# A change to a kernel

A Trainium2 kernel in raw Bass. Each change is traced through the code before it is run; then its result is given, and at the end why.

## The inputs

From the reference program:

~~~python
D_MODEL = 1024
BATCH = 1
SEQ = 512
DEPTH = 1
HEAD_DIM = 64
MIX_WIDTH = D_MODEL
ATTN_WIDTH = MIX_WIDTH // 2
ATTN_Q_HEADS = ATTN_WIDTH // HEAD_DIM
ATTN_KV_HEADS = 2
KV_WIDTH = ATTN_KV_HEADS * HEAD_DIM
WINDOW = 128
ATTN_BLOCK = 128
RWKV_WIDTH = MIX_WIDTH // 4
RWKV_HEADS = RWKV_WIDTH // HEAD_DIM
DECAY_LORA = 64
ICLR_LORA = 64
RWKV_LN_EPS = 64e-5
GLA_VAL_WIDTH = MIX_WIDTH // 4
GLA_HEADS = 4
GLA_VAL_DIM = GLA_VAL_WIDTH // GLA_HEADS
GLA_KEY_WIDTH = GLA_VAL_WIDTH // 2
GLA_KEY_DIM = GLA_KEY_WIDTH // GLA_HEADS
GLA_GATE_LORA = 16
GLA_GATE_NORMALIZER = 16.0
GLA_CHUNK = 64
IN_SPLITS = (ATTN_WIDTH, KV_WIDTH, KV_WIDTH, ATTN_WIDTH,
             3 * RWKV_WIDTH, RWKV_WIDTH,
             GLA_KEY_WIDTH, GLA_KEY_WIDTH, GLA_VAL_WIDTH, GLA_VAL_WIDTH)
IN_WIDTH = 2 * ATTN_WIDTH + 2 * KV_WIDTH + 4 * RWKV_WIDTH + 2 * GLA_KEY_WIDTH + 2 * GLA_VAL_WIDTH
NORM_EPS = 1e-6
DEPTH_2 = 2
N_META = 16
BLOCK_Q = 128
ROPE_THETA = 10000.0
RMS_EPS = 1e-6
def setup_inputs(seed=0):
    out = dict(first_inputs(seed))
    for name, value in second_inputs(seed + 1).items():
        if name != "x":
            out[name + "_2"] = value
    return out
def setup_inputs(seed=0):
    import zlib
    import numpy as np
    out = dict(_drawn_inputs(seed))
    spreads = {}
    factors = {'attn_sinks': 4.357,
     'rwkv_mu_w': 8.0,
     'rwkv_a0': 4.001,
     'rwkv_k_k': 5.165,
     'rwkv_k_a': 2.887,
     'rwkv_ln_w': 3.394,
     'rwkv_ln_b': 4.687,
     'gla_gk_b': 3.448,
     'gla_norm_w': 3.373,
     'da_lambda_q1_2': 8.0,
     'da_subln_2': 3.265,
     'dsa_norm_2': 4.327,
     'dsa_idx_k_norm_2': 5.623,
     'ffn_norm_2': 2.877,
     'ffn_conv_b_2': 2.923}
    for name, (base, spread) in spreads.items():
        noise = np.random.default_rng([zlib.crc32(name.encode()), seed]).standard_normal(out[name].shape)
        drawn = base * np.exp(spread * noise) if base else spread * noise
        out[name] = __import__('jax').numpy.asarray(drawn.astype(out[name].dtype))
    for name, factor in factors.items():
        out[name] = (out[name] * factor).astype(out[name].dtype)
    return out
~~~

## The kernel

This version passes the check below. Parts that the changes do not touch are left out, as marked.

~~~python
import math
from contextlib import ExitStack
import numpy as np
from concourse import mybir
P = 128
D = 1024
KT = D // P
T1 = 512
META = 16
T2 = T1 + META
HALF = T2 // 2
KEEP = META - 4
# ... lines 13 to 36 left out
N_OUT = 8
N_DA = 24
# ... lines 39 to 45 left out
S_DA = S_OUT1 + N_OUT
# ... lines 47 to 53 left out
N_SLOTS = S_DOWN1 + N_DOWN
def build(nc, ins, out_t):
# ... lines 56 to 78 left out
    psum = ctx.enter_context(nc.psum_tensor("banks", [P, 8, 512], F32))
    h = sb("h", [P, KT, T2])
    cols = sb("cols", [P, NCOL])
    ident = sb("ident", [P, P])
# ... lines 83 to 86 left out
    rs = sb("rs", [P, T2])
# ... lines 88 to 109 left out
        def take(self, *dims):
            n = int(np.prod(dims))
            v = self.base[:, self.at:self.at + n]
            self.at += n
            assert self.at <= self.size, (self.at, self.size)
            names = "abcd"[:len(dims)]
            if len(dims) == 1:
                return v
            return v.rearrange("p (" + " ".join(names) + ") -> p " + " ".join(names), **dict(zip(names[:-1], dims[:-1])))
# ... lines 119 to 185 left out
    cr.at = max(cr.at, g_end)
# ... lines 187 to 222 left out
        def take(self, name, at, dims):
            if at > self.at:
                rounded.enter_context(nc.sbuf_tensor("ahead_of_" + name, [P, at - self.at], F32))
            self.at = at + int(np.prod(dims))
            return rounded.enter_context(nc.sbuf_tensor(name, [P, *dims], F32R))
# ... lines 228 to 242 left out
    arena2 = second.enter_context(nc.sbuf_tensor("arena2", [P, ARENA2], F32))
# ... lines 244 to 251 left out
    vch = cb.take(2, T2)
    wch = vch[:, 0, :]
    pt = cb.take(2, 4 * P)
# ... lines 255 to 259 left out
    cb.at = ARENA2 - 8 * 2 * T2 - 5 * 1024
    vtok = cb.take(5, 1024)
    qz = cb.take(8, 2, T2)
    qs = qz.rearrange("p a b t -> p (a b) t")[:, 0:8, :]
    otok = arena2[:, rope_at:rope_at + 5 * D].rearrange("p (n m) -> p n m", n=5)
    cd = Carve(arena2[:, ARENA2 - 8 * T2:ARENA2], 8 * T2)
    esum = cd.take(80)
    osum = cd.take(40)
    oroot = cd.take(40)
    oeps = cd.take(40)
# ... lines 270 to 275 stand in the diff
    qlast = pt.rearrange("p a b -> p (a b)")[:, 0:8 * 32].rearrange("p (k m) -> p k m", k=8)
    last_rows_sb = pt.rearrange("p a b -> p (a b)")[:, 256:512].rearrange("p (k m) -> p k m", k=2)
    qi_sb = vtok.rearrange("p a b -> p (a b)")[:, 0:4 * T2].rearrange("p (a t) -> p a t", a=4)
    KEYS = slice(META, T2)
    LATER = slice(P, T2)
# ... lines 281 to 299 left out
    def prob(v, c):
        return prob_buf[:, v % 4, c, :]
# ... lines 302 to 320 left out
    scattered = [sem(f"scattered{i}") for i in range(2)]
    S = {n: sem(n) for n in names}
    block = ctx.enter_context(nc.Block())
    def bank(b, n=T1):
        return psum[:, b, 0:n]
    FOURTH = -1
    def first_bank(g):
# ... lines 328 to 334 stand in the diff
    THIRD = T2 // 3
    def first_norm_bank(a, n=1):
        return psum[:, a:a + n, HALF:HALF + THIRD]
    def halves(v):
        return v.rearrange("p (a b) -> p a b", a=2)
# ... lines 340 to 389 left out
    TILES = [(n, min(P, T2 - n * P)) for n in range(5)]
# ... lines 391 to 410 left out
    def idx_bank(u, c):
        n = IDX_UNITS[u][0]
        return psum[0:TILES[n][1], 6 + c, 0:keys(n) - META]
    def idx_relu(u, c):
        n = IDX_UNITS[u][0]
        return prob_more[0:TILES[n][1], u % 2 * 2 + c, 0:keys(n) - META]
# ... lines 417 to 433 stand in the diff
            return [(0, 0, slice(2 * P, 3 * P)), (1, 1, slice(0, 2 * P))]
        return [(0, n, slice(0, keys(n)))]
    def unit_sums(v, u):
        return 2 * (DA_COLS.index(DA_UNITS[v]) - (DA_UNITS[v][1] == 1) + u)
    def unit_cols(hd):
        first = DA_COLS.index((hd, 0))
# ... lines 440 to 469 left out
    def square(v, k):
        if k == 0:
            return square_sum(v)
        return prob1(1 + k % 2) if v == 2 else sq[:, k % 2, :]
    def tensor_block2(pe):
        mm = nc.tensor.matmul
        def slot(n):
            r, count = w_turn(n)
            pe.wait_ge(lo_summed[r], count)
            return [w.rearrange("p (k m) -> p k m", k=KT) for w in split_at(n)]
        ALL = ((0, HALF), (HALF, T2))
        KEPT = ((KEEP, KEEP + HALF_K), (KEEP + HALF_K, T2))
        OUTPUT = ((META, T2),)
        def both(g, w, x, j, k, first, last, parts=ALL):
# ... lines 484 to 494 left out
        def project(s0, groups, v, free, after=None, parts=ALL, between=None, parts_of=None, pair_of=lambda g: g):
            for g in groups:
                w = slot(s0 + g)
                free(g)
                for k in range(KT):
                    if g == 0:
                        pe.wait_ge(S["hn_ready"], hn_base(v) + k + 1)
                    last = both(pair_of(g), w, (hn_hi, hn_lo), k, k, k == 0, k == KT - 1, parts_of(g) if parts_of else parts)
                    if k == KT - 1:
                        last.then_inc(S["slot_used"], 1)
                    if between:
                        between(g, k)
                if g == 0:
                    norm_sum(v, parts)
                if after:
                    after(g)
# ... lines 511 to 517 stand in the diff
            last.then_inc(S["v_tr"], 1)
        def dsa_scores(v):
            p, n = DSA_UNITS[v]
            if v >= 2:
                pe.wait_ge(S["a_max"], DA_N + 2 * (v - 1))
            if p is None:
# ... lines 524 to 533 left out
        def dsa_attention():
            def transposes(v):
                p, n = DSA_UNITS[v]
                pe.wait_ge(S["a_prob"], DA_N + v + 1)
                pe.wait_ge(S["a_pt"], DA_N + v)
                if p is None:
                    for j, (_, kj) in enumerate(TILES):
                        last = nc.tensor.transpose(psum[0:kj, 4 + j // 4, j % 4 * P:(j % 4 + 1) * P], dsa_prob(v, 0)[:, j * P:j * P + kj], ident[:, :])
                else:
                    for part in dsa_maps(v):
                        for _, c, b, at in part:
                            for j in range(at.start, at.stop, P):
                                last = nc.tensor.transpose(psum[:, 4 + c, j:j + P], dsa_prob(v, c)[:, j:j + P], ident[:, :])
                last.then_inc(S["a_tr"], 1)
# ... lines 548 to 554 stand in the diff
                if p is None:
                    for j, (_, kj) in enumerate(TILES):
                        for g in range(4):
                            e = (4 * n + g) * P
                            last = mm(psum[32 * g:32 * g + 32, 6 + v % 2, 0:P], pt2[0:kj, v % 2, j // 4, j % 4 * P + 32 * g:j % 4 * P + 32 * g + 32],
                                      vtok[0:kj, j, e:e + P], start=j == 0, stop=j == 4)
                else:
                    for b, at in dsa_blocks(v):
                        o = slice(b * P, (b + 1) * P) if n == 1 else slice(0, P)
                        for j in range(b + 1):
                            for c in range(2):
                                e = p * P + 64 * c
                                last = mm(psum[64 * c:64 * c + 64, 6 + v % 2, o], vtok[:, j, e:e + 64],
                                          pt2[:, v % 2, c, at.start + j * P:at.start + (j + 1) * P], start=j == 0, stop=j == b)
                last.then_inc(S["a_pv"], 1)
            def turn_last(v):
                pe.wait_ge(S["a_o"], outputs_done(v) - 1)
                nc.tensor.transpose(psum[:, 6 + v % 2, P:2 * P], last_rows_sb[:, v % 2, :], ident[:, :]).then_inc(S["a_pv"], 1)
            N = len(DSA_UNITS)
            for v in range(N + 2):
# ... lines 575 to 578 left out
                if v >= 2:
                    values(v - 2)
                if v < N:
# ... lines 582 to 587 stand in the diff
                pe.wait_ge(S["a_exp"], v - 1)
            if hd is None:
# ... lines 590 to 596 left out
                for c in range(2):
                    last = mm(psum[:, 2 * c + 1, 4 * P - HALF:HALF], eye16b[0:16, :], causalb[0:16, 0:16], start=False, stop=True)
            else:
                for _, b, at in unit_blocks(v):
                    for c in range(2):
                        r = slice(64 * c, 64 * c + 64)
                        mm(psum[:, 2 * (v % 2) + c, at], qs[r, hd, b * P:(b + 1) * P], kz[r, hd, 0:keys(b)], start=True, stop=False)
# ... lines 604 to 662 stand in the diff
            pe.wait_ge(S["a_exp"], DA_N)
            pe.wait_ge(S["o_last"], 1)
            for k in range(KT):
                pe.wait_ge(S["o_split"], k + 1)
                for g in range(2):
                    last = both(g, w[g], (o_hi, o_lo), k, k, k == 0, k == KT - 1)
                    if k == KT - 1:
                        last.then_inc(S["slot_used"], 1)
                if k + 2 < KT:
                    output_transposes(k + 2)
        def residual(s0, base, first_free, parts=ALL, first=0):
            for g in range(first, KT):
                w = slot(s0 + g)
                if g >= 3:
                    pe.wait_ge(S["res_done"], base + g - 2)
                else:
                    first_free(g)
                for k in range(KT):
                    if g == 0:
                        pe.wait_ge(S["o_split"], base // 2 + k + 1)
                    last = both(g, w, (o_hi, o_lo), k, k, k == 0, k == KT - 1, parts)
                last.then_inc(S["slot_used"], 1)
        def residual_read(g, base):
            pe.wait_ge(S["res_done"], base + (7, 8, 6)[g])
        def ffn(i, v, s_up, s_down, base, up_parts=ALL, down_parts=ALL):
# ... lines 688 to 694 left out
            for g in range(KT - i):
                if g >= 3:
                    pe.wait_ge(S["res_done"], base + g - 2)
                else:
                    pe.wait_ge(S["u_evac"], N_UP * (i + 1))
                for part in range(3):
# ... lines 701 to 705 left out
                    last.then_inc(S["slot_used"], 1)
                    n += 1
        pe.wait_ge(S["once_act"], 1)
# ... lines 709 to 730 stand in the diff
                if k == 0:
                    pe.wait_ge(lo_summed[g], 16)
                for a, (lo, hi) in enumerate(ALL):
                    ins_ = mm(psum[:, 2 * g + a, 0:hi - lo], first_three[g][1][:, k, :], hn_hi[:, k, lo:hi], start=False, stop=last)
                if last:
                    ins_.then_inc(S["slot_used"], 1)
# ... lines 737 to 748 left out
        weight_rests(KT - 1, True)
        pe.wait_ge(S["sq_used"], KT - 1)
# ... lines 751 to 764 stand in the diff
            if g < 3:
                residual_read(g, 8)
                return
            if g == 7:
                pe.wait_ge(S["once_dve"], 9)
            g -= 3
            if g < G_QI:
                pe.wait_ge(S["once_dve"], 4)
            elif g < G_Q:
                pe.wait_ge(S["rope_read"], 8 + (g - G_QI) // 2 + 1)
            elif g < G_V:
                pe.wait_ge(S["rope_read"], 10 + (g - G_Q) // 2 + 1)
            else:
                pe.wait_ge(S["v_ch"], 8 + g + (g == N_DSA - 4) - G_V + 1)
# ... lines 779 to 782 left out
        def index_weights():
            pe.wait_ge(S["once_dve"], 2)
# ... lines 785 to 788 left out
        def index_weights_turned():
            pe.wait_ge(S["once_dve"], 6)
# ... lines 791 to 793 left out
        def index_key_folded():
            pe.wait_ge(S["once_dve"], 7)
            mm(psum[:, 7, 0:T1], fold[:, :], k_own, start=True, stop=True).then_inc(S["once_pe"], 1)
        def index_scores(g, k):
            if g == N_DSA - 1 and k == 2:
                for b in range(2):
                    pe.wait_ge(scattered[b], 128 * 9)
                pe.wait_ge(S["v_ch"], 8 + 7)
# ... lines 802 to 831 left out
        project(S_DSA, range(N_DSA), 4, dsa_free, dsa_after, between=index_scores, parts_of=dsa_parts, pair_of=dsa_pair)
# ... lines 833 to 864 left out
        r, count = w_turn(N_SLOTS - 1)
# ... lines 866 to 899 left out
            g.tensor_tensor(rope_t(i, 3), rope_t(i, 3), rope_t(i, 2), ALU.add).then_inc(S["rope_done"], 1)
# ... lines 901 to 919 left out
    def weight_high(act, n):
        if n >= N_SLOTS:
            return
        if n < S_DA:
            act.wait_ge(S["slot_used"], n - SPLIT + 1 if n >= S_SPLIT + SPLIT else S_IN1)
            act.wait_ge(*ring_loaded(n))
            nc.scalar.activation(ring_hi(n), ring_slot(n), ACT.Copy).then_inc(S["w_hi_done"], 1)
            return
        r, count = w_turn(n)
        act.wait_ge(hi_loaded[r], count)
        if n < S_DA + W_RING:
            act.wait_ge(S["slot_used"], S_DA)
        nc.scalar.activation(split_at(n)[1], split_at(n)[0].bitcast(F32), ACT.Copy, scale=-1.0).then_inc(S["w_negated"], 1)
    def act_block2(act, st):
        A = nc.scalar.activation
# ... lines 935 to 937 left out
        def ahead(n):
            weight_high(act, n + W_RING - 1)
        def norm_tile(v, k, gain):
# ... lines 941 to 945 left out
            A(square(v, k)[:, t], h[:, k, t], ACT.Square).then_inc(S["norm_sq"], 1)
# ... lines 947 to 954 left out
        def residual(v, s0, parts, base, gain=None, groups=KT):
            for g in range(groups):
                for part in range(parts):
                    ahead(s0 + parts * g + part)
                act.wait_ge(S["res_done"], base + g + 1)
                norm_tile(v, g, gain)
        def scatter(i, p, dst):
            act.wait_ge(S["rope_done"], i + 1)
            for r in range(4):
                m = 4 * p + r
                for half, src in enumerate((rope_t(i, 0), rope_t(i, 3))):
# ... lines 966 to 972 stand in the diff
            act.wait_ge(S["hd_tr"], base + j + 1)
            A(o_hi[:, j, 0:4 * P], turned(j), func, **kw).then_inc(S["o_hi"], 1)
        def last_high(layer, func=ACT.Copy, **kw):
            act.wait_ge(S["o_last_tr"], layer + 1)
            A(o_hi[:, :, 4 * P:T2], turned_last(), func, **kw).then_inc(S["o_last_hi"], 1)
        def da_exps(v):
            hd, n = DA_UNITS[v]
            act.wait_ge(S["a_max"], v + 1)
            if v >= 4:
                act.wait_ge(S["a_tr"], v - 3)
            for u, b, at in unit_blocks(v):
                for c in range(2):
                    if hd is None:
                        dst, src = halves(prob(v, c)), psum[:, 2 * c:2 * c + 2, 0:HALF]
                    else:
                        dst, src = prob(v, c)[:, at], psum[:, 2 * (v % 2) + c, at]
# ... lines 989 to 994 stand in the diff
                act.wait_ge(S["a_tr"], v + 1)
# ... lines 996 to 1004 stand in the diff
                act.wait_ge(S["a_o"], item + 1)
                if item:
                    act.wait_ge(S["hd_sum"], item)
                if hd is None:
                    A(osq[:, 4, :], otok[:, 4, 0:P], ACT.Square).then_inc(S["hd_sq"], 1)
                else:
                    A(osq[:, 0:4, :], otok[:, 0:4, hd * P:(hd + 1) * P], ACT.Square).then_inc(S["hd_sq"], 1)
            def root(batch, a, b):
                act.wait_ge(S["hd_var"], batch + 1)
                A(oroot[:, a:b], oroot[:, a:b], ACT.Sqrt).then_inc(S["hd_std"], 1)
            def high(j):
                output_high(j, 0, ACT.Identity, scale=stat2[:, 5:6])
            for v in range(DA_N):
# ... lines 1018 to 1032 stand in the diff
            p, n = DSA_UNITS[v]
            for j, part in enumerate([[(0, 0, None, slice(0, T2))]] if p is None else dsa_maps(v)):
                act.wait_ge(S["a_max"], DA_N + 2 * v + j + 1)
                for i, c, _, at in part:
# ... lines 1037 to 1039 left out
        def dsa_attention():
            def copy(v):
                p, n = DSA_UNITS[v]
                act.wait_ge(S["a_tr"], DA_N + v + 1)
                if v >= 2:
                    act.wait_ge(S["a_pv"], values_done(v - 2) - (v - 2 in LAST_AT))
                if p is None:
                    A(pt2[:, v % 2, 0, :], psum[:, 4, :], ACT.Copy)
                    A(pt2[0:16, v % 2, 1, 0:P], psum[0:16, 5, 0:P], ACT.Copy).then_inc(S["a_pt"], 1)
                else:
                    w = keys(n) + P * (n == 1)
                    A(pt2[:, v % 2, :, 0:w], psum[:, 4:6, 0:w], ACT.Copy).then_inc(S["a_pt"], 1)
            def high(first, end):
                for p in range(first, end):
                    act.wait_ge(S["a_o"], outputs_done(max(DSA_UNITS.index((p, 3)), LAST_AT[1])))
                    A(o_hi[:, p, :], oT[:, p, :], ACT.Copy).then_inc(S["o_hi"], 1)
# ... lines 1056 to 1063 left out
        def ffn(i, v, s_up):
            t = tokens(v + 1)
            def product_high(m):
                act.wait_ge(S["prod_done"], FT * i + m + 1)
                A(a_hi[:, m, t], u_c[:, (2 * m + 1) % 4, t], ACT.Copy).then_inc(S["a_hi_done"], 1)
# ... lines 1069 to 1089 left out
        for i in range(8):
            if i:
                ahead(S_DA + 2 * i)
                scatter(i - 1, (i - 1) % 4, to_plain_q if i <= 4 else to_k)
            if i == 0:
# ... lines 1095 to 1105 stand in the diff
        act.dma_start(sinT, ins["sinT"]).then_inc(S["rope_in"], 16)
        ffn(0, 3, S_UP0)
        residual(4, S_DOWN0, 3, 8, lambda k: col("dsa_norm", k))
        ahead(S_DSA)
        A(stat2[:, 6:7], ones[:, 0:1], ACT.Ln)
        act.wait_ge(S["slot_used"], S_DSA + 1)
# ... lines 1112 to 1114 left out
        act.wait_ge(S["once_dve"], 5)
        st.link(A(k_inv, k_inv, ACT.Ln, bias=eps_col))
        A(k_inv, k_inv, ACT.Exp, scale=-0.5).then_inc(S["once_act"], 1)
# ... lines 1118 to 1157 left out
    def vector_block2(ve, st):
        V = nc.vector
        def norm_tile(v, k, gain):
# ... lines 1161 to 1165 left out
            if k:
# ... lines 1167 to 1169 left out
                V.tensor_tensor(square_sum(v)[:, t], square_sum(v)[:, t], square(v, k)[:, t], ALU.add).then_inc(S["sq_used"], 1)
# ... lines 1171 to 1178 left out
        rs2 = halves(rs[:, :])
        cos2, sin2 = halves(cosT), halves(sinT)
        def rope(i, s0, g):
            ve.wait_ge(S["slot_used"], s0 + g + 2)
            if i >= 2:
                ve.wait_ge(scattered[i % 2], 128 * (i // 2))
# ... lines 1185 to 1196 left out
            V.tensor_tensor(x3, b, c, ALU.mult).then_inc(S["rope_read"], 1)
            if i >= 10:
                return
# ... lines 1200 to 1223 stand in the diff
            return V.scalar_tensor_tensor(out=out, in0=src, scalar=gain, in1=hi.bitcast(F32), op0=ALU.mult, op1=ALU.subtract)
        def output_low(j, base, gain=None):
            ve.wait_ge(S["o_hi"], base + j + 1)
# ... lines 1227 to 1230 left out
        def da_last_queries():
            for b in range(2):
                ve.wait_ge(scattered[b], 128 * 4)
            ve.wait_ge(S["zeroed"], 2)
            for par in range(2):
                last = V.tensor_copy(da_qlast[:, par:8:2, 16 * par:16 * par + 16], qs[:, par:8:2, 4 * P:T2])
            last.then_inc(S["once_dve"], 1)
        def da_soft(v):
            hd, n = DA_UNITS[v]
            ve.wait_ge(S["a_sc"], v + 1)
            if hd is None:
                V.tensor_reduce(stat[:, v % 4, 0:2], psum[:, 0:4, 0:HALF].rearrange("p (c a) t -> p c a t", c=2), AX.XY, ALU.min).then_inc(S["a_max"], 1)
            else:
                for u, b, at in unit_blocks(v):
                    last = V.tensor_reduce(stat[:, v % 4, 4 * u:4 * u + 2], psum[:, 2 * (v % 2):2 * (v % 2) + 2, at], AX.X, ALU.min)
                last.then_inc(S["a_max"], 1)
        def da_combine(v):
            hd, n = DA_UNITS[v]
            blocks = unit_blocks(v)
            s = stat[:, v % 4, 0:4 * len(blocks)].rearrange("p (u k) -> p u k", k=4)
            e = esum[:, unit_sums(v, 0):unit_sums(v, 0) + 2 * len(blocks)].rearrange("p (u c) -> p u c", c=2)
            ve.wait_ge(S["a_exp"], v + 1)
            st.link(V.reciprocal(s[:, :, 2:3], e[:, :, 1:2]))
            st.link(V.scalar_tensor_tensor(out=s[:, :, 3:4], in0=e[:, :, 0:1], scalar=nlam, in1=s[:, :, 2:3], op0=ALU.mult, op1=ALU.mult))
            for u, b, at in blocks:
                p0, p1 = (prob(v, c)[:, at] for c in range(2))
                last = V.scalar_tensor_tensor(out=p0, in0=p1, scalar=s[:, u, 3:4], in1=p0, op0=ALU.mult, op1=ALU.add)
            last.then_inc(S["a_prob"], 1)
        def da_attention():
            def out(hd):
                ve.wait_ge(S["a_pv"], DA_UNITS.index((hd, 3 if hd is not None else 4)) + 1)
                o = psum[:, item_bank(hd), :]
                if hd is None:
                    st.link(V.tensor_scalar(otok[:, 4, 0:P], o[:, 0:P], col("parity", 0), None, ALU.mult))
                    V.scalar_tensor_tensor(out=otok[:, 4, 0:P], in0=o[:, P:2 * P], scalar=col("parity", 1), in1=otok[:, 4, 0:P],
                                           op0=ALU.mult, op1=ALU.add).then_inc(S["a_o"], 1)
                else:
                    V.tensor_copy(otok[:, 0:4, hd * P:(hd + 1) * P], o.rearrange("p (n m) -> p n m", n=4)).then_inc(S["a_o"], 1)
            def square_sums(hd):
                ve.wait_ge(S["hd_sq"], DA_ITEMS.index(hd) + 1)
                if hd is None:
                    V.tensor_reduce(osum[:, LAST_COL:LAST_COL + 1], osq[:, 4:5, :], AX.X, ALU.add).then_inc(S["hd_sum"], 1)
                else:
                    V.tensor_reduce(osum[:, unit_cols(hd)], osq[:, 0:4, :], AX.X, ALU.add).then_inc(S["hd_sum"], 1)
            def variance(a, b, items):
                ve.wait_ge(S["hd_sum"], items)
                first = esum[:, 2 * a:2 * b:2]
                st.link(V.scalar_tensor_tensor(out=oeps[:, a:b], in0=first, scalar=EPS, in1=first, op0=ALU.mult, op1=ALU.mult))
                V.scalar_tensor_tensor(out=oroot[:, a:b], in0=osum[:, a:b], scalar=1.0 / P, in1=oeps[:, a:b], op0=ALU.mult, op1=ALU.add).then_inc(S["hd_var"], 1)
            def inverse(batch, a, b):
                ve.wait_ge(S["hd_std"], batch + 1)
                st.link(V.reciprocal(oroot[:, a:b], oroot[:, a:b]))
            def scale(hd):
                if hd is None:
                    V.tensor_scalar(otok[:, 4, 0:P], otok[:, 4, 0:P], oroot[:, LAST_COL:LAST_COL + 1], None, ALU.mult).then_inc(S["hd_done"], 1)
                    return
                o = otok[:, 0:4, hd * P:(hd + 1) * P]
                r = oroot[:, unit_cols(hd)].rearrange("p (n o) -> p n o", o=1)
                V.tensor_tensor(o, o, r.to_broadcast([P, 4, P]), ALU.mult).then_inc(S["hd_done"], 1)
# ... lines 1290 to 1307 stand in the diff
            scale(1)
            last_low(0, stat2[:, 5:6])
# ... lines 1310 to 1320 stand in the diff
            low(7)
        def dsa_soft(v):
            p, n = DSA_UNITS[v]
            if v >= 4:
                ve.wait_ge(S["a_tr"], DA_N + v - 3)
            ve.wait_ge(S["a_sc"], DA_N + v + 1)
# ... lines 1327 to 1336 left out
        def dsa_attention():
            def normalise(v):
                p, n = DSA_UNITS[v]
                maps = [(0, 0, None, slice(0, T2))] if p is None else [m for part in dsa_maps(v) for m in part]
                ve.wait_ge(S["a_exp"], DA_N + v + 1)
# ... lines 1342 to 1345 left out
                last.then_inc(S["a_prob"], 1)
            def out(v):
                p, n = DSA_UNITS[v]
                if p is None:
                    ve.wait_ge(S["a_pv"], values_done(v) - 1)
                    V.tensor_copy(last_rows_sb[:, v % 2, :], psum[:, 6 + v % 2, 0:P]).then_inc(S["a_o"], 1)
                else:
                    first = 0 if n == 1 else n
                    ve.wait_ge(S["a_pv"], values_done(v))
                    V.tensor_copy(oT[:, p, first * P:(n + 1) * P], psum[:, 6 + v % 2, 0:(n + 1 - first) * P]).then_inc(S["a_o"], 1)
            def out_last(v):
                n = DSA_UNITS[v][1]
                ve.wait_ge(S["a_pv"], values_done(v))
# ... lines 1359 to 1362 left out
                last.then_inc(S["a_o"], 1)
# ... lines 1364 to 1375 left out
        def residual(v, s0, parts, base, gain=None, groups=KT):
# ... lines 1377 to 1386 left out
        def ffn(i, v, s_up, s_down, base, gain=None):
# ... lines 1388 to 1395 left out
            for g in range(N_UP):
# ... lines 1397 to 1400 left out
                else:
                    V.tensor_tensor(halves(u_in[:, g % 4, KEEP + 2:T2 + 2]), kept_pair(g), halves(rs[:, KEEP:T2]), ALU.mult).then_inc(S["u_evac"], 1)
# ... lines 1403 to 1417 left out
        ve.wait_ge(S["slot_used"], S_DA)
# ... lines 1419 to 1437 left out
        st.did(V.scalar_tensor_tensor(out=cosT, in0=cosT, scalar=-0.125, in1=rs[:, :], op0=ALU.mult, op1=ALU.mult))
        st.link(V.scalar_tensor_tensor(out=sinT, in0=sinT, scalar=-0.125, in1=rs[:, :], op0=ALU.mult, op1=ALU.mult))
        for i in range(8):
            if i == 4:
                tables_times(-8.0)
            rope(i, S_DA, 2 * i)
            if i == 0:
# ... lines 1445 to 1451 stand in the diff
        norm_scale(4)
        ve.wait_ge(S["rope_in"], 80)
        ve.wait_ge(S["slot_used"], S_DSA + 1)
        V.tensor_scalar(k_own, bank(0), col("idx_norm"), col("half_sign"), ALU.mult, ALU.mult).then_inc(S["once_dve"], 1)
        st.link(V.tensor_tensor(k_rs, rs[:, KEYS], rs[:, KEYS], ALU.mult))
        scale_tables()
        ve.wait_ge(S["once_pe"], 2)
        V.scalar_tensor_tensor(out=k_inv, in0=bank(6), scalar=1.0 / P, in1=k_rs, op0=ALU.mult, op1=ALU.mult).then_inc(S["once_dve"], 1)
# ... lines 1460 to 1463 left out
        V.tensor_tensor(wch[:, LATER], psum[:, 5, 0:NL], rs[:, LATER], ALU.mult).then_inc(S["once_dve"], 1)
        ve.wait_ge(S["once_dve"], 4)
        V.tensor_tensor(k_own, k_own, k_rs, ALU.mult).then_inc(S["once_dve"], 1)
# ... lines 1467 to 1469 left out
        V.tensor_copy(ki2[:, KEYS], bank(7)).then_inc(S["once_dve"], 1)
        for n, w in TILES[1:]:
            last = V.tensor_scalar(wtok[0:w, n - 1, :], psum[0:w, 3, 8 * (n - 1):8 * n], 8.0 ** -0.5, None, ALU.mult)
        last.then_inc(S["once_dve"], 1)
        ve.wait_ge(S["once_dve"], 9)
# ... lines 1475 to 1519 left out
        def rounds_between(j):
            for r in range(taken + left * j // 6, taken + left * (j + 1) // 6):
                take_eight(r)
# ... lines 1523 to 1529 stand in the diff
                    dsa_soft(v)
            if j < 6:
                rounds_between(j)
# ... lines 1533 to 1535 left out
        last = KT - 1
        def last_residual(a):
            ve.wait_ge(S["slot_used"], N_SLOTS - 2 + a)
            V.tensor_tensor(h[:, last, END[a]], h[:, last, END[a]], psum[:, 2 * (last % 3) + a, 0:T1 // 2], ALU.add).then_inc(S["res_done"], 1)
        def final(a, tiles):
            ve.wait_ge(S["norm_std"], 7 + a)
            for k in tiles:
                if k < KT - 1:
                    ve.wait_ge(S["x_hi"], KT * 6 + k + 1)
                    V.tensor_tensor(h[:, k, END[a]], h[:, k, END[a]], rs[:, END[a]], ALU.mult).then_inc(S["final_done"], 1)
# ... lines 1546 to 1553 left out
    def _(sp):
# ... lines 1555 to 1561 left out
        def refill(n):
            if n < S_IN1 + RING1:
                sp.wait_ge(S["slot_used"], n - RING + 1)
            elif n < S_SPLIT + RING1:
                sp.wait_ge(S["slot_used"], n - RING1 + 1)
# ... lines 1567 to 1611 left out
    def _(pe):
        mm = nc.tensor.matmul
# ... lines 1614 to 1654 left out
        def in1(item, g, between=None):
# ... lines 1656 to 1739 left out
        for g in range(11, N_IN1):
            def between(k, at=8 * (g - 11)):
# ... lines 1742 to 1806 left out
        for c, at in enumerate(G_STATE_AT):
# ... lines 1808 to 1978 left out
    def _(pool):
# ... lines 1980 to 2011 left out
    def _(act):
        A = nc.scalar.activation
# ... lines 2014 to 2033 left out
        def take(item):
            if item == 1:
                act.wait_ge(S["slot_used"], S_SPLIT)
            elif item < 8 and item != 0:
                act.wait_ge(S["slot_used"], S_IN1 + item)
            elif item == 0:
                act.wait_ge(S["lora_done"], 1)
            elif item < 13:
                act.wait_ge(S["lora_done"], 2 + item - 8)
            else:
                act.wait_ge(S["slot_used"], S_IN1 + item - 6 + 1)
            return in_bank(item)
        def evac(dst, item, func=ACT.Copy, part=slice(0, P), **kw):
            return A(dst, in_bank(item)[part], func, **kw)
        def ahead(g):
            act.wait_ge(S["slot_used"], S_IN1 + g + 1)
            weight_high(act, S_IN1 + g + SPLIT)
# ... lines 2051 to 2142 left out
        A(r_dec, sg, ACT.Copy, scale=-math.exp(-0.5)).then_inc(S["r_pointwise"], 1)
# ... lines 2144 to 2224 left out
    def _(ve):
        V = nc.vector
# ... lines 2227 to 2278 left out
        V.scalar_tensor_tensor(out=norm_tmp[:, 0:T1], in0=gz, scalar=-1.0, in1=gz, op0=ALU.mult, op1=ALU.min).then_inc(S["g_absz"], 1)
        weight_low(ve, S_IN1 + 7 + SPLIT)
        ve.wait_ge(S["g_ln"], 1)
        st.link(V.scalar_tensor_tensor(out=gz, in0=gz, scalar=0.0, in1=norm_tmp[:, 0:T1], op0=ALU.min, op1=ALU.subtract))
# ... lines 2283 to 2669 left out
~~~

## The check

Each version is built for the chip and then run in the instruction-level simulator with its race detector on. The run must end, and the outputs must be finite and agree with the reference within bounds. A version can fail by a data race, a semaphore race, a deadlock, NaN or inf, wrong values, a read of memory that it has not written, or a refusal by the build. The simulator fills memory that was never written with NaN and refuses most reads of bytes that still belong to an earlier tile.

## Change 1, to the kernel above

~~~diff
--- before.py
+++ after.py
@@ -270,6 +270,7 @@
     osq = cd.take(5, P)
     da_qlast = cd.take(8, 32)
     pt_last = cd.take(P)
+    vtail = cd.take(8, 16)
     cs = Carve(arena2[:, ARENA2 - 8 * T2:ARENA2], 8 * T2)
     pt2 = cs.take(2, 2, 4 * P)
     prob_more = cs.take(4, T2)
@@ -328,7 +329,7 @@
         return 6 if g == FOURTH else 2 * (g % 3)
     def da_pair(g):
         if g >= 16:
-            return g
+            return 1 if g == 16 else FOURTH
         return FOURTH if g % 4 == 3 else g % 4
     def pair(g, parts=P):
         return psum[0:parts, first_bank(g):first_bank(g) + 2, 0:HALF]
@@ -417,17 +418,24 @@
     def turned(j):
         return psum[:, 6 + (j + 1) % 2, :]
     def turned_last():
-        return psum[:, 5, 0:P].rearrange("p (j t) -> p j t", j=8)
+        return psum[:, 4, 0:P].rearrange("p (j t) -> p j t", j=8)
     DA_COLS = [(hd, n) for hd in range(8) for n in range(4)]
-    LAST_COL = 16
+    LAST_COL = 28
     DA_COLS.insert(LAST_COL, (None, 4))
     DA_UNITS = [(hd, n) for hd, n in DA_COLS if n]
     DA_LAST = DA_UNITS.index((None, 4))
-    DA_ITEMS = [0, 1, 2, 3, None, 4, 5, 6, 7]
+    DA_ITEMS = [0, 1, 2, 3, 4, 5, 6, None, 7]
     DA_ENDS = {DA_UNITS.index((hd, 3) if hd is not None else (None, 4)): hd for hd in DA_ITEMS}
     DA_N = len(DA_UNITS)
     def item_bank(hd):
-        return 6 + DA_ITEMS.index(hd) % 2
+        return 7 if hd is None else 5
+    DA_SPACED = 3 * 7
+    def turn_bank(v):
+        return 6 if v > DA_SPACED and v % 2 == 0 else 4
+    def da_scattered(hd):
+        if hd is None:
+            return ((0, 128 * 4), (1, 128 * 4))
+        return ((hd // 2 % 2, 128 * (3 if hd < 4 else 4)),)
     def unit_blocks(v):
         hd, n = DA_UNITS[v]
         if n == 1:
@@ -511,7 +519,7 @@
         def v_transpose(j, base):
             pe.wait_ge(S["v_ch"], base + j + 1)
             if j >= 1:
-                pe.wait_ge(S["v_tok"], base + j)
+                pe.wait_ge(S["v_tok"], base + 1 + j)
             for n, w in TILES:
                 dst = psum[:, 6, n * P:(n + 1) * P] if n < 4 else psum[0:16, 7, 0:P]
                 last = nc.tensor.transpose(dst, vch[:, j % 2, n * P:n * P + w], ident[:, :])
@@ -548,7 +556,7 @@
             def values(v):
                 p, n = DSA_UNITS[v]
                 if v == 0:
-                    pe.wait_ge(S["v_tok"], 16)
+                    pe.wait_ge(S["v_tok"], 17)
                 pe.wait_ge(S["a_pt"], DA_N + v + 1)
                 if v >= 2:
                     pe.wait_ge(S["a_o"], outputs_done(v - 2))
@@ -582,6 +590,13 @@
                     transposes(v)
         def da_scores(v):
             hd, n = DA_UNITS[v]
+            if n in (1, 4):
+                for b, count in da_scattered(hd):
+                    pe.wait_ge(scattered[b], count)
+            if hd is None:
+                pe.wait_ge(S["once_dve"], 3)
+            if v == 1:
+                pe.wait_ge(S["v_ch"], 1)
             if v in (DA_LAST, DA_LAST + 1):
                 pe.wait_ge(S["a_exp"], v)
             elif v >= 2:
@@ -604,59 +619,71 @@
                     for c in range(2):
                         last = mm(psum[:, 2 * (v % 2) + c, at.stop - P:at.stop], identb[:, :], causalb[:, :], start=False, stop=True)
             last.then_inc(S["a_sc"], 1)
-        def da_attention():
-            def transposes(v):
-                hd, n = DA_UNITS[v]
-                pe.wait_ge(S["a_prob"], v + 1)
-                if v in (DA_LAST, DA_LAST + 1):
-                    pe.wait_ge(S["a_pt"], v)
-                elif v >= 2:
-                    pe.wait_ge(S["a_pt"], v - 1)
-                for j in range(n + 1 + (n == 1)):
-                    kj = TILES[j][1]
-                    o = psum[:, 4 + v % 2, j * P:(j + 1) * P] if j < 4 else psum[0:16, 5, 0:P]
-                    last = nc.tensor.transpose(o, prob(v, 0)[:, j * P:j * P + kj], ident[:, :])
-                last.then_inc(S["a_tr"], 1)
-            def values(v):
-                hd, n = DA_UNITS[v]
-                if v == 0:
-                    pe.wait_ge(S["v_tok"], 8)
-                pe.wait_ge(S["a_pt"], v + 1)
-                item = DA_ITEMS.index(hd)
-                if n in (1, 4) and item >= 2:
-                    pe.wait_ge(S["a_o"], item - 1)
-                if hd is None:
-                    for j, (_, kj) in enumerate(TILES):
-                        for g in range(4):
-                            r = slice(32 * g, 32 * g + 32)
-                            w = pt[:, v % 2, j * P + 32 * g:j * P + 32 * g + 32] if j < 4 else pt_last[0:16, r]
-                            last = mm(psum[r, item_bank(hd), 0:2 * P], w, vtok[0:kj, j, 2 * g * P:2 * (g + 1) * P], start=j == 0, stop=j == 4)
-                else:
-                    for _, b, at in unit_blocks(v):
-                        for j in range(b + 1):
-                            w = pt[:, v % 2, at.start + j * P:at.start + (j + 1) * P]
-                            last = mm(psum[:, item_bank(hd), b * P:(b + 1) * P], w, vtok[:, j, hd * P:(hd + 1) * P], start=j == 0, stop=j == b)
-                last.then_inc(S["a_pv"], 1)
-            for v in range(DA_N + 1):
-                if v + 3 < DA_N:
-                    da_scores(v + 3)
-                if v < DA_N:
-                    transposes(v)
-                if v:
-                    values(v - 1)
+        def da_transposes(v):
+            hd, n = DA_UNITS[v]
+            pe.wait_ge(S["a_prob"], v + 1)
+            pe.wait_ge(S["v_tok"], min(v // 3 + 1, 9) if v < DA_SPACED else 9)
+            if v > DA_SPACED + 1:
+                pe.wait_ge(S["a_pt"], v - 1)
+            elif v >= 1:
+                pe.wait_ge(S["a_pt"], v)
+            for j in range(n + 1 + (n == 1)):
+                kj = TILES[j][1]
+                o = psum[:, turn_bank(v), j * P:(j + 1) * P] if j < 4 else psum[0:16, 6, 0:P]
+                last = nc.tensor.transpose(o, prob(v, 0)[:, j * P:j * P + kj], ident[:, :])
+            last.then_inc(S["a_tr"], 1)
+        def da_values_of(v):
+            hd, n = DA_UNITS[v]
+            pe.wait_ge(S["a_pt"], v + 1)
+            item = DA_ITEMS.index(hd)
+            if n == 1:
+                pe.wait_ge(S["v_tok"], hd + 1)
+                if item:
+                    pe.wait_ge(S["a_o"], min(item, 7))
+            if hd is None:
+                pe.wait_ge(S["v_tok"], 9)
+                for j, (_, kj) in enumerate(TILES):
+                    for g in range(4):
+                        r = slice(32 * g, 32 * g + 32)
+                        w = pt[:, v % 2, j * P + 32 * g:j * P + 32 * g + 32] if j < 4 else pt_last[0:16, r]
+                        last = mm(psum[r, item_bank(hd), 0:2 * P], w, vtok[0:kj, j, 2 * g * P:2 * (g + 1) * P], start=j == 0, stop=j == 4)
+            else:
+                for _, b, at in unit_blocks(v):
+                    for j in range(b + 1):
+                        w = pt[:, v % 2, at.start + j * P:at.start + (j + 1) * P]
+                        last = mm(psum[:, item_bank(hd), b * P:(b + 1) * P], w, vtok[:, j, hd * P:(hd + 1) * P], start=j == 0, stop=j == b)
+            last.then_inc(S["a_pv"], 1)
+        def da_step(v):
+            if v < DA_N:
+                da_transposes(v)
+            if v:
+                da_values_of(v - 1)
+            if v + 3 < DA_N:
+                da_scores(v + 3)
+        def da_value_turned(j):
+            pe.wait_ge(S["v_ch"], j + 1)
+            if j:
+                pe.wait_ge(S["a_pt"], 3 * j)
+                pe.wait_ge(S["v_tok"], j)
+            for n in range(4):
+                last = nc.tensor.transpose(psum[:, 4, n * P:(n + 1) * P], vch[:, j % 2, n * P:(n + 1) * P], ident[:, :])
+            last.then_inc(S["v_tr"], 1)
+        def da_tails_turned():
+            pe.wait_ge(S["v_ch"], 8)
+            for j in range(8):
+                last = nc.tensor.transpose(psum[0:16, 6 + j // 4, j % 4 * P:(j % 4 + 1) * P], vtail[:, j, :], ident[:, :])
+            last.then_inc(S["v_tr"], 1)
         def output_transposes(j):
             pe.wait_ge(S["hd_done"], j + 2)
             if j >= 2:
                 pe.wait_ge(S["o_split"], j - 1)
-            elif j == 1:
-                pe.wait_ge(S["a_o"], 9)
             for n in range(4):
                 last = nc.tensor.transpose(turned(j)[:, n * P:(n + 1) * P], otok[:, n, j * P:(j + 1) * P], ident[:, :])
             last.then_inc(S["hd_tr"], 1)
         def da_output():
             pe.wait_ge(S["hd_done"], 1)
             pe.wait_ge(S["a_pt"], DA_N)
-            nc.tensor.transpose(psum[:, 5, 0:P], otok[:, 4, 0:P], ident[:, :]).then_inc(S["o_last_tr"], 1)
+            nc.tensor.transpose(psum[:, 4, 0:P], otok[:, 4, 0:P], ident[:, :]).then_inc(S["o_last_tr"], 1)
             w = [slot(S_DAO), slot(S_DAO + 1)]
             output_transposes(0)
             output_transposes(1)
@@ -709,22 +736,31 @@
         def da_free(g):
             if 4 <= g < 16:
                 pe.wait_ge(S["rope_read"], (g - 4) // 2 + 1)
-            elif 16 <= g < 19:
-                pe.wait_ge(S["rope_read"], 8 if g == 17 else 7)
-            elif g >= 19:
-                pe.wait_ge(S["v_ch"], g - 19 + 1)
+            elif 16 <= g < 18:
+                pe.wait_ge(S["rope_read"], 7 + g - 16)
+            elif g >= 18:
+                pe.wait_ge(S["v_ch"], g - 16)
+        def da_between(g, k):
+            j = g - 16
+            if j == 0 and k == 2:
+                da_scores(0)
+            if j == 1:
+                if k == 0:
+                    da_value_turned(0)
+                    da_scores(1)
+                if k == 2:
+                    da_scores(2)
+                if k in (4, 6):
+                    da_step((k - 4) // 2)
+            if j > 1 and k in (2, 5):
+                da_step(3 * j - 3 + (k == 5))
         def da_after(g):
-            if g > 16:
-                v_transpose(g - 17, 0)
-        def first_da_scores(g, k):
-            if g == N_DA - 1 and k == 1:
-                for b in range(2):
-                    pe.wait_ge(scattered[b], 128 * 4)
-                pe.wait_ge(S["v_ch"], N_DA - 2 - 16)
-                da_scores(0)
-            if g == N_DA - 1 and k == 3:
-                pe.wait_ge(S["v_ch"], N_DA - 1 - 16)
-                da_scores(1)
+            j = g - 16
+            if j >= 1:
+                da_step(3 * j - 1)
+                da_value_turned(j)
+            if j == 7:
+                da_tails_turned()
         first_three = [[w.rearrange("p (k m) -> p k m", k=KT) for w in split_at(S_DA + g)] for g in range(3)]
         def weight_rests(k, last):
             for g in range(3):
@@ -751,14 +787,13 @@
         for a in range(3):
             last = mm(first_norm_bank(a)[:, 0, :], ones[:, :], square_sum(2)[:, a * THIRD:(a + 1) * THIRD], start=True, stop=True)
         last.then_inc(S["norm_sum"], 1)
-        project(S_DA, range(3, N_DA), 2, da_free, da_after, between=first_da_scores, pair_of=da_pair)
-        da_scores(2)
-        v_transpose(7, 0)
-        pe.wait_ge(S["once_dve"], 3)
-        da_attention()
+        project(S_DA, range(3, N_DA), 2, da_free, da_after, between=da_between, pair_of=da_pair)
+        for v in range(DA_SPACED, DA_N + 1):
+            da_step(v)
         da_output()
         def da_o_free(g):
             pe.wait_ge(S["a_pt"], DA_N)
+            pe.wait_ge(S["a_o"], 9)
         residual(S_DAO, 0, da_o_free, first=2)
         ffn(0, 3, S_UP0, S_DOWN0, 8)
         def dsa_free(g):
@@ -966,7 +1001,7 @@
                     at = 64 * (m % 2) + 32 * half
                     act.dma_start(dst(m)[at:at + 32], src[32 * r:32 * r + 32, :]).then_inc(scattered[i % 2], 16)
         def to_tokens(j):
-            act.wait_ge(S["v_tr"], 8 + j + 1)
+            act.wait_ge(S["v_tr"], 9 + j + 1)
             A(vtok[:, 0:4, j * P:(j + 1) * P], psum[:, 6, :].rearrange("p (n m) -> p n m", n=4), ACT.Copy)
             A(vtok[0:16, 4, j * P:(j + 1) * P], psum[0:16, 7, 0:P], ACT.Copy).then_inc(S["v_tok"], 1)
         def output_high(j, base, func=ACT.Copy, **kw):
@@ -989,6 +1024,12 @@
                     e = unit_sums(v, u) + c
                     last = A(dst, src, ACT.Exp, bias=stat[:, v % 4, 4 * u + c:4 * u + c + 1], scale=-1.0, accum_out=esum[:, e:e + 1])
             last.then_inc(S["a_exp"], 1)
+        def da_to_tokens(j):
+            act.wait_ge(S["v_tr"], j + 1)
+            A(vtok[:, 0:4, j * P:(j + 1) * P], psum[:, 4, :].rearrange("p (n m) -> p n m", n=4), ACT.Copy).then_inc(S["v_tok"], 1)
+        def da_tails_to_tokens():
+            act.wait_ge(S["v_tr"], 9)
+            A(vtok[0:16, 4, :].rearrange("p (a m) -> p a m", a=2), psum[0:16, 6:8, :], ACT.Copy).then_inc(S["v_tok"], 1)
         def da_attention():
             def copy(v):
                 hd, n = DA_UNITS[v]
@@ -996,9 +1037,9 @@
                 if v >= 2:
                     act.wait_ge(S["a_pv"], v - 1)
                 w = min(n + 1 + (n == 1), 4) * P
-                last = A(pt[:, v % 2, 0:w], psum[:, 4 + v % 2, 0:w], ACT.Copy)
+                last = A(pt[:, v % 2, 0:w], psum[:, turn_bank(v), 0:w], ACT.Copy)
                 if hd is None:
-                    last = A(pt_last[0:16, :], psum[0:16, 5, 0:P], ACT.Copy)
+                    last = A(pt_last[0:16, :], psum[0:16, 6, 0:P], ACT.Copy)
                 last.then_inc(S["a_pt"], 1)
             def square(hd):
                 item = DA_ITEMS.index(hd)
@@ -1018,15 +1059,21 @@
                 if v + 2 < DA_N:
                     da_exps(v + 2)
                 copy(v)
-                if v - 3 in DA_ENDS:
-                    square(DA_ENDS[v - 3])
-                if v == DA_N - 2:
-                    root(0, 0, 25)
+                if v - 2 in DA_ENDS:
+                    square(DA_ENDS[v - 2])
+                j = v // 3 + 1
+                if v % 3 == 0 and j < 8:
+                    ahead(S_DA + 16 + j)
+                if v % 3 == 2 and j < 8:
+                    da_to_tokens(j)
+                if v == DA_SPACED - 1:
+                    da_tails_to_tokens()
+            root(0, 0, 29)
             last_high(0, ACT.Identity, scale=stat2[:, 5:6])
             high(0)
             square(7)
             high(1)
-            root(1, 25, 33)
+            root(1, 29, 33)
             for j in range(2, 8):
                 high(j)
         def dsa_exps(v):
@@ -1095,11 +1142,10 @@
                 norm_root(2)
             ahead(S_DA + 2 * i + 1)
         scatter(7, 3, to_k)
-        for g in range(16, N_DA):
-            if g == N_DA - 1:
-                for v in range(2):
-                    da_exps(v)
-            ahead(S_DA + g)
+        da_exps(0)
+        ahead(S_DA + 16)
+        da_to_tokens(0)
+        da_exps(1)
         da_attention()
         residual(3, S_DAO, 1, 0, lambda k: col("ffn_norm", k))
         act.dma_start(cosT, ins["cosT"]).then_inc(S["rope_in"], 16)
@@ -1200,24 +1246,10 @@
             ve.wait_ge(S["rope_read"], i + 1)
             V.tensor_tensor(whole[0], whole[0], whole[1], ALU.subtract)
             V.tensor_tensor(whole[3], whole[3], whole[2], ALU.add).then_inc(S["rope_done"], 1)
-        def da_values():
-            def to_tokens(j):
-                ve.wait_ge(S["v_tr"], j + 1)
-                V.tensor_copy(vtok[:, 0:4, j * P:(j + 1) * P], psum[:, 6, :].rearrange("p (n m) -> p n m", n=4))
-                V.tensor_copy(vtok[0:16, 4, j * P:(j + 1) * P], psum[0:16, 7, 0:P]).then_inc(S["v_tok"], 1)
-            for j in range(8):
-                if j == 6:
-                    da_last_queries()
-                if j == 7:
-                    for v in range(2):
-                        da_soft(v)
-                ve.wait_ge(S["slot_used"], S_DA + 16 + j + 1)
-                V.tensor_tensor(halves(vch[:, j % 2, :]), pair(16 + j), rs2, ALU.mult).then_inc(S["v_ch"], 1)
-                if j:
-                    to_tokens(j - 1)
-            da_combine(0)
-            da_soft(2)
-            to_tokens(7)
+        def da_value(j):
+            ve.wait_ge(S["slot_used"], S_DA + 16 + j + 1)
+            V.tensor_tensor(vtail[:, j, :], psum[:, first_bank(da_pair(16 + j)) + 1, 4 * P - HALF:HALF], rs[:, 4 * P:T2], ALU.mult)
+            V.tensor_tensor(halves(vch[:, j % 2, :]), pair(da_pair(16 + j)), rs2, ALU.mult).then_inc(S["v_ch"], 1)
         def low_half(out, src, hi, gain):
             if gain is None:
                 return V.tensor_tensor(out, src, hi.bitcast(F32), ALU.subtract)
@@ -1290,18 +1322,20 @@
             def low(j):
                 output_low(j, 0, stat2[:, 5:6])
             for v in range(DA_N):
-                if v:
-                    da_combine(v)
-                if v and v + 2 < DA_N:
+                da_combine(v)
+                if v + 2 < DA_N:
                     da_soft(v + 2)
+                if v - 2 in DA_ENDS:
+                    out(DA_ENDS[v - 2])
                 if v - 3 in DA_ENDS:
-                    out(DA_ENDS[v - 3])
-                if v - 4 in DA_ENDS:
-                    square_sums(DA_ENDS[v - 4])
-                if v - 4 == DA_UNITS.index((5, 3)):
-                    variance(0, 25, 7)
-            square_sums(6)
-            inverse(0, 0, 25)
+                    square_sums(DA_ENDS[v - 3])
+                j = v // 3 + 1
+                if v % 3 == 2 and j < 8:
+                    da_value(j)
+                if v == 5:
+                    da_last_queries()
+            variance(0, 29, 8)
+            inverse(0, 0, 29)
             scale(None)
             scale(0)
             out(7)
@@ -1310,11 +1344,11 @@
             low(0)
             scale(2)
             square_sums(7)
-            variance(25, 33, 9)
+            variance(29, 33, 9)
             low(1)
             scale(3)
             low(2)
-            inverse(1, 25, 33)
+            inverse(1, 29, 33)
             for j in range(4, 8):
                 scale(j)
                 low(j - 1)
@@ -1445,7 +1479,9 @@
                 V.tensor_tensor(wi_w, wi_w, col("dsa_norm", 0, 8).rearrange("p (k o) -> p k o", o=1).to_broadcast([P, KT, 32]), ALU.mult).then_inc(S["once_dve"], 1)
                 V.tensor_tensor(fold[:, 0:64], ident[:, 0:64], ident[:, 64:P], ALU.add)
                 V.tensor_tensor(fold[:, 64:P], ident[:, 0:64], ident[:, 64:P], ALU.add)
-        da_values()
+        da_soft(0)
+        da_value(0)
+        da_soft(1)
         da_attention()
         residual(3, S_DAO, 1, 0, lambda k: col("ffn_norm", k))
         ffn(0, 3, S_UP0, S_DOWN0, 8, lambda k: col("dsa_norm", k))
@@ -1523,7 +1559,7 @@
         for j in range(8):
             ve.wait_ge(S["slot_used"], S_DSA + G_V + j + 1)
             if j >= 2:
-                ve.wait_ge(S["v_tr"], 8 + j - 1)
+                ve.wait_ge(S["v_tr"], 9 + j - 1)
             V.tensor_tensor(halves(vch[:, j % 2, :]), pair(dsa_pair(G_V + j)), rs2, ALU.mult).then_inc(S["v_ch"], 1)
             if j == 6:
                 for v in range(2):
~~~

### Trace

1. The diff in order.
 - `vtail = cd.take(8, 16)`: 128 new floats per partition.
 - `da_pair`: group 16 to banks 2-3, groups 17-23 to 6-7.
 - `turned_last` to bank 4; `LAST_COL` 28; `DA_ITEMS` puts None eighth; `item_bank` 5, or 7 for None; new `DA_SPACED`, `turn_bank`, `da_scattered`.
 - `v_tok` and `v_tr` bases up by one for the second attention (17, 9).
 - PE: scores wait on `scattered`; transposes, values and scores become `da_step`, interleaved into groups 17-23; value turns use bank 4, tails banks 6-7.
 - `output_transposes` loses `a_o` 9; `da_o_free` gains it.
 - ACT: `da_to_tokens`, tails and `ahead` move into the unit loop, and the squares come one trip earlier in it.
 - DVE: `da_values` goes, `da_value` comes; `out`, `square_sums` and `da_last_queries` move; variance is split at 29.

2. Space. `cd` has 8*528 = 4224 floats. The takes are 80+40+40+40+640+256+128+128 = 1352, so it fits. `qs` is the first 8*T2 floats of `qz` and `cd` lies over the second 8*T2, so they do not meet.

3. Unit numbering. Heads 0-6 give units 0-20, None is 21, head 7 is 22-24, and `DA_N` = 25. `DA_ENDS` holds 2, 5, ..., 20, 21, 24. `LAST_COL` 28 matches 7*4. The first variance takes columns 0..28 after `hd_sum` 8 (items 0-6 and None), the second 29..32. The counts agree.

4. Can `scattered` 384 be met by the wrong DMAs? Each scatter adds 8*16 = 128. Scatters 0, 2 and 4 bring semaphore 0 to 384. Scatter 6 needs `rope_done` 7, and rope(6) itself waits `scattered[0]` >= 384. Its increments therefore start only after that count; semaphore 1 with rope(7) is the same. Heads 4-7 wait for 512. No mixed meeting.

5. Banks at the start. Group 16 waits `rope_read` 7 (groups 12 and 13 read: banks 0-3). Score 0 takes banks 0-1. Group 17 waits `rope_read` 8 (banks 4-7). Score 1 takes banks 2-3 after `v_ch` 1. Group 18 waits `v_ch` 2. All ordered.

6. Bank 4 alternates. `da_value_turned(j)` waits `a_pt` 3j; transposes of unit 3j wait `v_tok` j+1, posted by `da_to_tokens(j)` at ACT trip 3j-1. Unit 21 waits `v_tok` 9, which covers the tails in banks 6-7. Unit 22 in bank 6 waits `a_pt` 22, after the copy of unit 21's tail. Unit 23 (bank 4) waits `a_pt` 22; unit 24 (bank 6) waits 23. Each closes.

7. Is `vch` overwritten before it is turned, given that the old `v_tr` waits in DVE are gone? `da_value(j)` runs at DVE trip 3j-1, after `da_combine(3j-1)` waits `a_exp` 3j. That exponential is issued at ACT trip 3j-3, behind `da_to_tokens(j-1)` at trip 3j-4, which waited `v_tr` j. Value j-2 is already turned. Closed indirectly.

8. Deadlock, middle trip j = 2 (group 18). Step 3 at k=2 and step 4 at k=5 issue scores 6 and 7. DVE trip 5 needs `a_exp` 6 and `a_sc` 8, the second behind those steps, then `slot_used` of group 18, posted before `da_after`. Step 5 and turn 2 follow. Values of unit 3 in step 4 need `a_o` 1, posted by `out(0)` at DVE trip 4, which needs `a_pv` 3 from step 3 and `a_sc` 7 from step 3. No cycle. Last trips: score 21 needs `a_exp` 21 from ACT trip 18, which needs score 20 of step 17; score 22 needs `a_exp` 22 from ACT trip 19. No cycle there. `ahead(S_DA+16+j)` follows copy 3j-3, which group 16+j's own steps feed.

9. Removed waits in DVE. `da_values` called `da_last_queries()` at j == 6, before all of `da_attention`. That helper holds `ve.wait_ge(scattered[b], 128 * 4)` for both semaphores. It protected more than the read of `qs`: `otok = arena2[:, rope_at:rope_at + 5 * D]`, by its offset's name, lies on the rope buffers, and `scatter` reads `rope_t(i, 0)` and `rope_t(i, 3)` by DMA. Is the first write of `otok` still behind that wait?

10. In the new loop `if v - 2 in DA_ENDS: out(DA_ENDS[v - 2])` fires first at v = 4 (end 2, head 0), writing `otok[:, 0:4, 0:P]`. `da_last_queries()` runs at `v == 5`, one trip later. The waits DVE has passed by then need testing: rope(6) and rope(7) waited for 384 only (scatters 0-5). `da_soft(6)` at trip 4 waits `a_sc` 7, and PE's score 6 (head 2) waited `scattered[1]` >= 384. Heads 4 and 6, which wait for 512, are units 12 and 18, not yet scored. ACT issued scatters 6 and 7 in its stream but never waited for them. The Trainium skill's DMA page says that the full completion semaphore is what shows a DMA's data has landed; issue gives no such order.

11. Do the bytes meet? `out(0)` writes floats 0-127, 1024-1151, 2048-2175 and 3072-3199 from `rope_at`. If the rope buffers are two sets of four 528-float rows from `rope_at`, as `rope_t(i, k)` and the alternating `scattered[i % 2]` indicate, then 0-127 is `rope_t(6, 0)`, 2048-2111 is the end of `rope_t(6, 3)`, and 2112-2175 the start of `rope_t(7, 0)`. All three are sources of scatters 6 and 7. The line that sets `rope_at` is left out; the name and the old placement carry this. DVE writes what DMAs may still read, with no wait between.

12. Remaining places. Bank 5: head hd waits `a_o` hd, head 7 waits 7, and None has bank 7. `da_output` writes bank 4 after `a_pt` 25; output transposes use 7 and 6, already copied out. Residual group 2 (banks 4-5) waits `a_o` 9, after `o_last`. The `once_dve` order keeps `da_last_queries` third. Second attention: `v_tok` 9+8 = 17 and `v_tr` 9+j+1 agree.

13. Weighing. The slots, semaphore totals and bank handovers hold. What stays open is the write of `otok` at DVE trip 4 against the DMA reads of scatters 6 and 7, whose completion is awaited only at trip 5. The forecast is a data race in SBUF there, with some doubt because the rope layout is not printed.

Verdict before the run: it fails with a data race (chance of passing: 27 in 100).

### Result

The version failed with a data race.

~~~text
RaceCondition: Single-core race (core 0)
WRITE(arena2) without proper synchronization with prior op READ(arena2) that updates scattered0 to 400, but this WRITE only waited on scattered0 >= 384. The prior op is SDMA packets on HWDGE queue of Activation (qActDynamicHW) engines 0,1,2,3,4,5,6,7,8,9,10,11,12,13,14,15 (#51 on engine 0).
Prior Instruction I-15298 : ACT DMACopy wait:S[rope_done]>=7 out=[dt.float32@arena2_set+3168:[[29376, 32], [1, 528]]] in=[dt.float32@arena2_set+5280:[[29376, 32], [1, 528]]] queue=qActDynamicHW mode=Copy oob_is_err=True cce_op=AluOpType.bypass single_packet=False ant_dge_precooked=False  update:S[scattered0]+=16
Current Instruction I-17628 : DVE TensorCopy wait:S[a_pv]>=3 out=[dt.float32@arena2_set+5280:[[29376, 128], [1024, 4], [1, 128]]] in=[dt.float32@banks_set+2560:[[4096, 128], [1, 512]]]  update:S[a_o]++1
~~~

## Trying a fix

Steps 9 to 11 found it: `out(0)` at trip 4 (`a_pv` 3) writes `arena2_set+5280`, which scatter 6 (`rope_done` 7) still reads, knowing `scattered0` only to 384. Waits for 512 of both semaphores order the first `otok` write after scatters 6 and 7; `da_last_queries`, one trip earlier, supplies both.

~~~diff
--- before.py
+++ after.py
@@ -1333,5 +1333,5 @@
                 if v % 3 == 2 and j < 8:
                     da_value(j)
-                if v == 5:
+                if v == 3:
                     da_last_queries()
             variance(0, 29, 8)
~~~

At the end of trip 3 DVE waits for 512 on both semaphores, before trip 4 writes `otok`. ACT issued all eight scatters before its attention loop, and their `rope_done` counts need no later DVE work, so no cycle arises. The third `once_dve` increment stays before score 21, and `da_qlast` keeps its own space. The `zeroed` wait comes earlier, but likely long satisfied. The main risk is a later fault that the first race hid. Chance of passing: 77 in 100.

The patched version passed the check.

The pass confirms that `out(0)` is now ordered after all eight scatters and that the earlier wait closes no cycle; the patched version was not run on a chip. It cures the fault and keeps the whole change. It gives up only the overlap of scatters 6 and 7 with DVE trips 4 and 5. The forecast's word on `zeroed` guesses at left-out lines.

## Why change 1 failed

The rule is in the DMA page of the Trainium skill: a DMA's full completion increment is what shows that it is done, so a count that earlier scatters already supplied says nothing of the last two.

In the kernel before the change, the helper with the full wait ran at `j == 6` of `da_values`, ahead of every `out`, and so protected `otok`.

A chip has no other order here either: DVE could overwrite rotated values that scatter 6 has yet to read, so rows sent by `to_k` could be wrong. Whether the timing ever gets that close is not run.

The trace in hindsight. Steps 9 and 10 decided it, and both hold. Steps 9 and 11 rested on a left-out line for `rope_at` and on a supposed layout of the rope rows. The message settles the first overlap, since the DMA's source and DVE's output start at the same address; the overlaps with `rope_t(6, 3)` and `rope_t(7, 0)` stay unshown. The patched version, which differs in one line, supports the closures of banks, slots and deadlock in steps 2 to 8 and 12.

To carry over. When a helper that contains DMA completion waits is moved later, list what followed it in the old order: every write to the DMA's source bytes, under whatever buffer name, and every read or write of its destination. Check that each is still ordered, directly or through another engine, after a wait for the full count of that DMA.
